# A change to a kernel

A Trainium2 kernel in Tile for eight cores. Each change is traced through the code before it is run; then its result is given, and at the end why.

## The inputs

From the reference program:

~~~python
D_MODEL = 1024
BATCH = 1
SEQ = 2048
DEPTH = 1
CTX_LEN = 256
GRID_W = 64
MIX_WIDTH = D_MODEL
CONV_WIDTH = MIX_WIDTH // 2
RG_WIDTH = MIX_WIDTH - CONV_WIDTH
CONV_K = 31
CONV_PAD = (CONV_K - 1) // 2
RG_CONV_K = 4
RG_PAD_L = RG_CONV_K // 2
RG_PAD_R = RG_CONV_K - 1 - RG_PAD_L
RG_HEADS = 8
RG_HEAD_DIM = RG_WIDTH // RG_HEADS
RG_C = 8.0
FFN_DIM = ((11 * D_MODEL // 4 + 127) // 128) * 128
FFN_CONV_K = 3
N_MOD = 6
LN_EPS = 1e-5
DEEPNORM_ALPHA = (2.0 * DEPTH) ** 0.25
DEEPNORM_BETA = (8.0 * DEPTH) ** -0.25
COL_CONV_GATE = CONV_WIDTH
COL_RG_X = 2 * CONV_WIDTH
COL_RG_GATE = 2 * CONV_WIDTH + RG_WIDTH
IN_COLS = 2 * CONV_WIDTH + 2 * RG_WIDTH
kernel_name = "hybrid_conformer_rglru_dit_trunk"
~~~

The reference program's inputs, by name, type and shape, before any split over the cores:

~~~text
x: bfloat16 [1, 2048, 1024]
c: bfloat16 [1, 1024]
ctx: bfloat16 [1, 256, 1024]
c_ctx: bfloat16 [1024]
w_ada: bfloat16 [1, 1024, 6144]
b_ada: bfloat16 [1, 6144]
w_in: bfloat16 [1, 1024, 2048]
conv_w: bfloat16 [1, 31, 512]
conv_b: bfloat16 [1, 512]
conv_ln_g: bfloat16 [1, 512]
conv_ln_b: bfloat16 [1, 512]
rg_conv_w: bfloat16 [1, 4, 512]
rg_conv_b: bfloat16 [1, 512]
rg_wa: bfloat16 [1, 2, 8, 64, 64]
rg_ba: bfloat16 [1, 2, 512]
rg_wx: bfloat16 [1, 2, 8, 64, 64]
rg_bx: bfloat16 [1, 2, 512]
rg_lambda: bfloat16 [1, 2, 512]
w_out: bfloat16 [1, 1024, 1024]
ln1_g: bfloat16 [1, 1024]
ln1_b: bfloat16 [1, 1024]
ffn_up: bfloat16 [1, 1024, 5632]
ffn_dw: bfloat16 [1, 3, 3, 5632]
ffn_dw_b: bfloat16 [1, 5632]
ffn_down: bfloat16 [1, 2816, 1024]
ln2_g: bfloat16 [1, 1024]
ln2_b: bfloat16 [1, 1024]
~~~

## The kernel

This version passes the check below. Parts that the changes do not touch are left out, as marked.

~~~python
from concourse import bass, mybir
from concourse.libnrt import PhysicalAddress, get_dma_mask_from_physical, logical_to_physical_core_id
from concourse.masks import make_identity
BF = mybir.dt.bfloat16
F32 = mybir.dt.float32
A = mybir.ActivationFunctionType
O = mybir.AluOpType
E = mybir.EngineType
G = [list(range(8))]
ALPHA = 2.0 ** 0.25
EPS = 1e-5
DBG = None
def input_shard_spec():
    s8 = ("core_a", "core_b", "hbm")
    return {
        "x": (None, s8, None),
        "ctx": (None, s8, None),
        "conv_w": (None, None, s8),
        "conv_b": (None, s8),
        "rg_conv_w": (None, None, s8),
        "rg_conv_b": (None, s8),
        "rg_wa": (None, None, s8, None, None),
# ... lines 23 to 27 left out
def kernel(tc, ins, outs):
    nc = tc.nc
    with tc.manual_schedule(engines={E.PE, E.Activation, E.DVE, E.Pool}):
        body(tc, nc, ins, outs[0])
def body(tc, nc, ins, out):
    def dbg(name, ap):
        if DBG is None:
            return
        d = nc.dram_tensor(name, list(ap.shape), ap.dtype)
        nc.sync.dma_start(out=d[tuple(slice(None) for _ in ap.shape)], in_=ap)
        DBG.append(name)
    def xchg(dst, items):
        with tc.collective(replica_groups=G, shared_outs=[dst], sems=1) as cc:
            (r,) = cc.sems
            tot = 0
            for o, i, form, pat, sizes in items:
                tot += cc.remote_dma_broadcast_einops(o, i, remote_sem=r, sizes=sizes, **{form: pat})
            cc.wait_inc(r, tot, acquire=[dst])
    def a2a(dst, o, i):
        xchg(dst, [(o, i, "rearrange", "R p S c -> S p R c", None)])
    def gather(dst, o, i):
        xchg(dst, [(o, i, "repeat", "R p f -> S p R f", None)])
# ... lines 50 to 54 left out
    ):
        def bank(i, dt=F32, shape=None):
            return pp.tile(shape or [128, 512], dt, name=f"pb{i}", tag=f"pb{i}")
        def hold(ap):
            nc.vector.memset(ap, 0.0)
        ident = cp.tile([128, 128], BF, name="ident")
        make_identity(nc, ident[:])
        eps = cp.tile([128, 1], F32, name="eps")
        nc.vector.memset(eps[:], EPS)
        ones_bd = cp.tile([128, 128], BF, name="ones_bd")
# ... lines 65 to 67 left out
        id64 = cp.tile([128, 64], BF, name="id64")
        nc.vector.tensor_tensor(id64[:], ident[:, 0:64], ident[:, 64:128], O.add)
        id32 = cp.tile([128, 32], BF, name="id32")
        nc.vector.tensor_tensor(id32[:], id64[:, 0:32], id64[:, 32:64], O.add)
        WU = cp.tile([128, 8, 704], BF, name="WU")
        DW = cp.tile([128, 6, 9, 32], BF, name="DW")
        DWB = cp.tile([128, 4, 6], F32, name="DWB")
        P3c = cp.tile([128, 32], F32, name="P3c")
        A2 = cp.tile([128, 8, 4], F32, name="A2")
        A2f = A2[:].rearrange("p r b -> p (r b)")
        LT = cp.tile([128, 2, 1024], BF, name="LT")
        LTd = LT[:, :, 0:512]
        h2s = cp.tile([128, 2, 8, 128], BF, name="h2s")
        xr1 = cp.tile([128, 2, 1024], BF, name="xr1")
        A2b = cp.tile([128, 32], BF, name="A2b")
        junk = cp.tile([128, 1], F32, name="junk")
        def warm(func):
            nc.scalar.activation(junk[:], eps[:], func)
        def heat(n, bs):
            for i in range(n):
                mm(bank(bs[i % 2])[:], lhsT=ident[:], rhs=ident[:].unsqueeze(1).to_broadcast([128, 4, 128]), start=True, stop=True)
        with tc.sbuf_pool(name="mix", bufs=1) as mp:
            cin = mp.tile([128, 2, 8], BF, name="cin")
# ... lines 91 to 93 left out
            wadaA = mp.tile([128, 8, 256], BF, name="wadaA")
            nc.sync.dma_start(out=wadaA[:], in_=wada_src[:, :, bass.ds(pid * 256, 256)])
            PbA = mp.tile([2, 128], BF, name="PbA")
# ... lines 97 to 99 left out
            x_sb = mp.tile([128, 2, 1024], BF, name="x_sb", tag="x_sb")
# ... lines 101 to 105 left out
            ctx_sb = mp.tile([32, 1024], BF, name="ctx_sb")
            nc.scalar.dma_start(out=ctx_sb[:], in_=ins["ctx"][0])
            warm(A.Silu)
            win = [mp.tile([128, 8, 512], BF, name=f"win{i}", tag=f"win{i}") for i in range(4)]
            win_src = ins["w_in"][0].rearrange("(k p) n -> p k n", p=128)
            def load_win(i, n):
                c0 = 256 * n
                nc.sync.dma_start(
                    out=win[i][:, :, c0 : c0 + 256], in_=win_src[:, :, 512 * i + c0 : 512 * i + c0 + 256]
                )
            load_win(2, 0)
            P1 = mp.tile([40, 128], BF, name="P1")
# ... lines 118 to 125 left out
            XL = mp.tile([128, 2056], BF, name="XL")
            XC = mp.tile([128, 264], BF, name="XC")
# ... lines 128 to 131 left out
            U = mp.tile([128, 8, 158], BF, name="U")
            nc.gpsimd.memset(U[0:64, 0, 0:15], 0.0)
            nc.gpsimd.memset(U[64:128, 7, 143:158], 0.0)
            A1 = mp.tile([128, 8, 4], F32, name="A1")
            YC = mp.tile([128, 8, 128], BF, name="YC")
            YH = mp.tile([128, 8, 128], BF, name="YH")
# ... lines 138 to 142 left out
            def send(dsts, items):
                r, tot = next(sems), 0
                for o, i, form, pat, sizes in items:
                    tot += cc.remote_dma_broadcast_einops(o, i, remote_sem=r, sizes=sizes, **{form: pat})
                cc.wait_inc(r, tot, acquire=dsts)
            def send_a2a(dst, o, i):
                send([dst], [(o, i, "rearrange", "R p S c -> S p R c", None)])
            def send_gather(dst, i):
                send([dst], [(dst, i, "repeat", "R p f -> S p R f", None)])
            WA = mp.tile([128, 2, 128], BF, name="WA")
            nc.vector.memset(WA[:], 0.0)
            WAc = mp.tile([128, 2, 64], BF, name="WAc")
            wadaB = mp.tile([128, 8, 512], BF, name="wadaB", tag="wadaB")
            P3 = mp.tile([32, 128], BF, name="P3")
            P3a = mp.tile([4, 128], BF, name="P3a")
            P2 = mp.tile([9, 2, 352], BF, name="P2")
            PB = mp.tile([6, 128], BF, name="PB")
            nc.gpsimd.memset(PB[:], 0.0)
            def load_wadaB():
                nc.vector.tensor_copy(wadaB[:, 0, 0:512:256], rx[:, 7, 0:2])
                for n in range(2):
                    c0 = 256 * n
                    nc.sync.dma_start(
                        out=wadaB[:, :, c0 : c0 + 256], in_=wada_src[:, :, bass.ds(2048 + c0 + pid * 512, 256)]
                    )
                nc.sync.dma_start(
                    out=P3a[:],
                    in_=ins["b_ada"][:, bass.ds(2048 + pid * 512, 512)].rearrange("o (m n) -> (o m) n", m=4),
                )
            def load_params():
                hold(P3[0:8, 0:2])
                for i, nm in enumerate(["ln1_g", "ln1_b"]):
                    nc.sync.dma_start(out=P3[8 * i : 8 * i + 8, :], in_=ins[nm][0, :].rearrange("(k p) -> k p", p=128))
                for i, nm in enumerate(["conv_ln_g", "conv_ln_b"]):
                    nc.sync.dma_start(
                        out=P3[16 + 8 * i : 24 + 8 * i, :].rearrange("r (q c) -> r q c", q=2),
                        in_=ins[nm][0, :].rearrange("(r c) -> r c", c=64).unsqueeze(1).to_broadcast([8, 2, 64]),
                    )
                nc.sync.dma_start(
                    out=P2[:],
                    in_=ins["ffn_dw"][0].rearrange("a b (g c) -> (a b) g c", g=2)[:, :, bass.ds(pid * 352, 352)],
                )
                for g in range(2):
                    b_src = ins["ffn_dw_b"]
                    nc.sync.dma_start(
                        out=PB[3 * g : 3 * g + 2, :],
                        in_=b_src[0, bass.ds(2816 * g + pid * 352, 256)].rearrange("(i c) -> i c", c=128),
                    )
                    nc.sync.dma_start(
                        out=PB[3 * g + 2 : 3 * g + 3, 0:96], in_=b_src[:, bass.ds(2816 * g + 256 + pid * 352, 96)]
                    )
            wo_src = ins["w_out"][0].rearrange("(r p) d -> p r d", p=64)
            WO = {}
            def load_wo(i, t):
                WO[i] = mp.tile([128, 4, 1024], BF, name=f"WO{i}", tag=t)
                hold(WO[i][:, 0, 0:2])
                for q in range(2):
                    nc.sync.dma_start(out=WO[i][64 * q : 64 * q + 64], in_=wo_src[:, 4 * i : 4 * i + 4, :])
            up_src = ins["ffn_up"][0].rearrange("(k p) (g n) -> p k g n", p=128, g=2)
            def load_late():
                hold(WU[:, 0, 0:704:64])
                for g in range(2):
                    for c0, n, d0 in ((0, 256, 256 * g), (256, 64, 512 + 64 * g), (320, 32, 640 + 32 * g)):
                        nc.sync.dma_start(out=WU[:, :, d0 : d0 + n], in_=up_src[:, :, g, bass.ds(pid * 352 + c0, n)])
                hold(LT[:, :, 0])
                for i, nm in enumerate(["ln1_g", "ln1_b"]):
                    nc.sync.dma_start(out=LT[:, i, :], in_=ins[nm][:, :].to_broadcast([128, 1024]))
            cc16 = mp.tile([128, 2, 8], BF, name="cc16")
            nc.scalar.activation(cc16[:], cin[:], A.Silu)
            ptb = bank(3, BF, [128, 1024])
            nc.tensor.transpose(ptb[:, 0:2], PbA[:], ident[0:2, 0:2])
            bA = mp.tile([128, 2], F32, name="bA")
            nc.vector.tensor_copy(bA[:], ptb[:, 0:2])
            a1p = bank(4)
            for m in range(2):
                for j in range(8):
# ... lines 219 to 225 left out
            a1 = mp.tile([128, 4], F32, name="a1")
# ... lines 227 to 238 left out
            A1f = A1[:].rearrange("p r (b c) -> p (r b) c", b=2)
            warm(A.Softplus)
            xT = mp.tile([128, 8, 2, 128], BF, name="xT")
            ctxT = mp.tile([128, 8, 32], BF, name="ctxT")
            for q in range(2):
                tp = bank(q, BF, [128, 8, 128])
                for k in range(8):
                    nc.tensor.transpose(tp[:, k, :], x_sb[:, q, 128 * k : 128 * k + 128], ident[:])
                for h in range(2):
                    nc.vector.tensor_copy(xT[:, :, h, 64 * q : 64 * q + 64], tp[:, :, 64 * h : 64 * h + 64])
            tpc = bank(2, BF, [128, 8, 128])
            for k in range(8):
                nc.tensor.transpose(tpc[:, k, 0:32], ctx_sb[:, 128 * k : 128 * k + 128], ident[0:32, 0:32])
            nc.vector.tensor_copy(ctxT[:], tpc[:, :, 0:32])
            hT = mp.tile([128, 8, 2, 144], BF, name="hT")
# ... lines 254 to 260 left out
            ctm = mp.tile([128, 8, 32], BF, name="ctm")
            nc.gpsimd.tensor_tensor(ctm[:], ctxT[:], A1f[:, 8:16, 1:2].to_broadcast([128, 8, 32]), O.mult)
            for h in range(2):
# ... lines 264 to 268 left out
                )
            pt1 = bank(5, BF, [128, 1024])
            nc.tensor.transpose(pt1[:, 0:40], P1[:], ident[0:40, 0:40])
            P1c = mp.tile([128, 40], F32, name="P1c")
            nc.vector.tensor_copy(P1c[:], pt1[:, 0:40])
            CW = mp.tile([128, 2, 64], BF, name="CW")
            for p in range(2):
                for o in range(2):
                    sl = slice(64 * o, 64 * o + 64)
                    c = 31 + 2 * p + o
                    nc.vector.tensor_scalar(CW[sl, p, :], id64[sl, :], P1c[sl, c : c + 1], None, O.mult)
            sp = mp.tile([128, 4], F32, name="sp")
            nc.scalar.activation(sp[:, 0:1], P1c[:, 39:40], A.Softplus, scale=-1.0)
            warm(A.Tanh)
            nc.vector.tensor_scalar(sp[:, 1:2], sp[:, 0:1], -4.0, None, O.mult)
            nc.vector.tensor_scalar(sp[:, 2:3], sp[:, 0:1], 4.0, None, O.mult)
            hb2 = mp.tile([128, 2], F32, name="hb2")
            nc.vector.tensor_scalar(hb2[:], P1c[:, 37:39], 0.5, None, O.mult)
            for d in range(2):
                sl = slice(64 * d, 64 * d + 64)
                nc.vector.tensor_copy(WA[sl, :, sl], WAc[sl])
            ax = mp.tile([128, 2, 1024], BF, name="ax")
            nc.vector.tensor_scalar(ax[:], x_sb[:], ALPHA, None, O.mult)
            CD = mp.tile([128, 31, 64], BF, name="CD")
            P1h = mp.tile([128, 31], F32, name="P1h")
            nc.vector.tensor_scalar(P1h[:], P1c[:, 0:31], 0.5, None, O.mult)
            nc.gpsimd.tensor_tensor(
                CD[:],
                id64[:].unsqueeze(1).to_broadcast([128, 31, 64]),
                P1h[:].unsqueeze(2).to_broadcast([128, 31, 64]),
                O.mult,
            )
            for n in range(5):
                mm(bank(6 + n % 2)[:], lhsT=ident[:], rhs=x_sb[:, 0, 0:512], start=True, stop=True)
            rx = mp.tile([128, 8, 144], BF, name="rx")
            for g, (s0, n) in enumerate(((0, 3), (3, 3), (6, 2))):
                ps = bank(g)
                pv = ps[:, 0:432].rearrange("p (s c) -> p s c", s=3)
                for s in range(n):
                    w0 = 64 * (s0 + s)
                    for k in range(8):
                        for h in range(2):
                            mm(
                                pv[64 * h : 64 * h + 64, s, :],
                                lhsT=win[2][:, k, w0 : w0 + 64],
                                rhs=hT[:, k, h, :],
                                start=k == 0,
                                stop=k == 7,
                            )
                nc.scalar.copy(rx[:, s0 : s0 + n, :], pv[:, 0:n, :])
            pat = "R (h p) S c -> S p R h c"
            send(
                [XL[:], XC[:]],
                [
                    (
                        t[64 * o : 64 * o + 64, 2 - o : n + 2 - o].rearrange("p (R h c) -> p R h c", R=8, h=2),
                        rx[:, :, c0 : c0 + cn],
                        "rearrange",
                        pat,
                        {"h": 2},
                    )
                    for o in range(2)
                    for t, n, c0, cn in ((XC, 256, 128, 16), (XL, 2048, 0, 128))
                ],
            )
            load_wadaB()
            hold(win[3][:, 0, 0:512:256])
            load_win(3, 0)
            load_wo(2, "win2")
            load_win(3, 1)
            us = mp.tile([128, 8, 128], BF, name="us")
            tg = mp.tile([128, 8, 128], BF, name="tg")
            def proj_h(w, half, b, mid=None):
                ps = bank(b).rearrange("p (s c) -> p s c", s=4)
                for s in range(4):
                    if s == 2 and mid is not None:
                        mid()
                    w0 = 64 * (4 * half + s)
                    for k in range(8):
                        for h in range(2):
                            mm(
                                ps[64 * h : 64 * h + 64, s, :],
                                lhsT=win[w][:, k, w0 : w0 + 64],
                                rhs=hT[:, k, h, 0:128],
                                start=k == 0,
                                stop=k == 7,
                            )
                return ps
            def cg(half, mid=None):
                ps = proj_h(1, half, 4 + half, mid)
                nc.scalar.activation(tg[:, 4 * half : 4 * half + 4, :], ps, A.Tanh, scale=0.5)
            def cv(half, mid):
                ps = proj_h(0, half, (6, 5)[half], mid)
                sl = slice(4 * half, 4 * half + 4)
                nc.vector.scalar_tensor_tensor(us[:, sl, :], tg[:, sl, :], 1.0, ps, O.add, O.mult)
            pgate = {}
            def gate_mm(half):
                pg = bank((6, 5)[half]).rearrange("p (s c) -> p s c", s=4)
                for s in range(4):
                    w0 = 64 * (4 * half + s)
                    for k in range(8):
                        for q in range(2):
                            mm(
                                pg[64 * q : 64 * q + 64, s, :],
                                lhsT=win[3][:, k, w0 : w0 + 64],
                                rhs=hT[:, k, :, 64 * q : 64 * q + 64],
                                start=k == 0,
                                stop=k == 7,
                            )
                pgate[half] = pg
            L = 2304
            xr = mp.tile([128, L], BF, name="xr")
            ta = mp.tile([128, L], F32, name="ta")
            av = mp.tile([128, L], F32, name="av")
            u1 = mp.tile([128, L], BF, name="u1")
            hs = mp.tile([128, L], BF, name="hs")
            chunks = [(0, 256)] + [(256 + 512 * c, 512) for c in range(4)]
            A2s, TI = {}, {}
            def rg_conv(c):
                c0, n = chunks[c]
                src, t0, T = (XC, 0, 256) if c0 == 0 else (XL, c0 - 256, 2048)
                pc = bank((0, 1, 0, 1, 3)[c])
                for p in range(2):
                    f = src[:, t0 + 2 * p : t0 + 2 * p + n]
                    e = T - t0 + 2 * p
                    b = src[:, e - n : e][:, ::-1]
                    mm(pc[0:64, 0:n], lhsT=CW[:, p, :], rhs=f, start=p == 0, stop=p == 1)
                    mm(pc[64:128, 0:n], lhsT=CW[:, p, :], rhs=b, start=p == 0, stop=p == 1)
                sl = slice(c0, c0 + n)
                nc.vector.tensor_scalar(xr[:, sl], pc[:, 0:n], P1c[:, 36:37], None, O.add)
            def rg_a2(c):
                c0, n = chunks[c]
                sl = slice(c0, c0 + n)
                a2 = A2s[c] = mp.tile([128, 512], F32, name="a2", bufs=2)
                nc.gpsimd.tensor_tensor(a2[:, 0:n], av[:, sl], av[:, sl], O.mult)
            def rg_gates(c, now=True):
                c0, n = chunks[c]
                sl = slice(c0, c0 + n)
                pa = bank((2, 3, 2, 0, 2)[c])
                px = bank((7, 4, 7, 1, 7)[c])
                mm(pa[:, 0:n], lhsT=WA[:, 0, :], rhs=xr[:, sl], start=True, stop=True)
                mm(px[:, 0:n], lhsT=WA[:, 1, :], rhs=xr[:, sl], start=True, stop=True)
                nc.scalar.activation(ta[:, sl], pa[:, 0:n], A.Tanh, scale=0.5, bias=hb2[:, 0:1])
                ti = TI[c] = mp.tile([128, 512], BF, name="ti", bufs=3)
                nc.scalar.activation(ti[:, 0:n], px[:, 0:n], A.Tanh, scale=0.5, bias=hb2[:, 1:2])
                nc.scalar.activation(av[:, sl], ta[:, sl], A.Exp, scale=sp[:, 1:2], bias=sp[:, 1:2])
                if now:
                    rg_a2(c)
                nc.scalar.activation(ta[:, sl], ta[:, sl], A.Tanh, scale=sp[:, 2:3], bias=sp[:, 2:3])
            def rg_u(c):
                c0, n = chunks[c]
                sl = slice(c0, c0 + n)
                nc.vector.scalar_tensor_tensor(u1[:, sl], TI[c][:, 0:n], 1.0, xr[:, sl], O.add, O.mult)
                nc.vector.scalar_tensor_tensor(ta[:, sl], A2s[c][:, 0:n], 1.0, ta[:, sl], O.add, O.mult)
            def rg_scan(c):
                c0, n = chunks[c]
                sl = slice(c0, c0 + n)
                sq = mp.tile([128, 512], BF, name="sq", bufs=5)
                nc.scalar.activation(sq[:, 0:n], ta[:, sl], A.Sqrt, scale=0.25)
                e = nc.vector if c < 2 else nc.gpsimd
                e.tensor_tensor(u1[:, sl], u1[:, sl], sq[:, 0:n], O.mult)
                init = 0.0 if c0 == 0 else hs[:, c0 - 1 : c0]
                nc.vector.tensor_tensor_scan(hs[:, sl], av[:, sl], u1[:, sl], init, O.mult, O.add)
            cps = []
            def conv_taps(k0, k1):
                if not cps:
                    cps.extend([bank(3), bank(4)])
                for k in range(k0, k1):
                    for h in range(2):
                        for q in range(2):
                            mm(
                                cps[h][64 * q : 64 * q + 64, :],
                                lhsT=CD[64 * h : 64 * h + 64, k, :],
                                rhs=U[64 * h : 64 * h + 64, :, 64 * q + k : 64 * q + k + 64],
                                start=k == 0,
                                stop=k == 30,
                            )
            def ada2():
                pb = bank(3, BF, [128, 1024])
                nc.tensor.transpose(pb[:, 32:36], P3a[:], ident[0:4, 0:4])
                a2p = bank(5)
                for m in range(4):
                    for j in range(8):
                        mm(
                            a2p[:, m : m + 1],
                            lhsT=wadaB[:, j, 128 * m : 128 * m + 128],
                            rhs=cc16[:, 0:1, j],
                            start=j == 0,
                            stop=j == 7,
                        )
                P3b = mp.tile([128, 4], F32, name="P3b")
                nc.vector.tensor_copy(P3b[:], pb[:, 32:36])
                a2c = mp.tile([128, 4], F32, name="a2c")
                nc.vector.tensor_tensor(a2c[:], a2p[:, 0:4], P3b[:], O.add)
                send_gather(A2[:], a2c[:])
            G1r = mp.tile([128, 1024], BF, name="G1r")
            G2r = cp.tile([128, 1024], BF, name="G2r")
            def bcast_row(o, c0, bs):
                for e in range(2):
                    pg = bank(bs[e])
                    for k in range(4):
                        c = c0 + 4 * e + k
                        mm(
                            pg[:, 128 * k : 128 * k + 128],
                            lhsT=A2b[:, c : c + 1].to_broadcast([128, 128]),
                            rhs=ident[:],
                            start=True,
                            stop=True,
                        )
                    nc.scalar.copy(o[:, 512 * e : 512 * e + 512], pg[:])
            def fold(e, i, j):
                e.tensor_tensor(WO[i][:, j], WO[i][:, j], G1r[:], O.mult)
            DWc = cp.tile([128, 6, 10], F32, name="DWc")
            DWn = cp.tile([128, 6], F32, name="DWn")
            dwp = []
            def dw_a():
                P2x = mp.tile([9, 2, 128], BF, name="P2x")
                nc.vector.tensor_copy(P2x[:, 0, :].rearrange("p (g c) -> p g c", g=2), P2[:, :, 256:320])
                for g in range(2):
                    for o in range(2):
                        c0 = 64 * (1 - g) + 32 * o
                        nc.vector.tensor_copy(P2x[:, 1, c0 : c0 + 32], P2[:, g, 320:352])
                return P2x
            def dw_in(P2x):
                pb = bank(7, BF, [128, 1024])
                dwp.append(pb)
                blocks = [P2[:, 0, 0:128], P2[:, 0, 128:256], P2[:, 1, 0:128], P2[:, 1, 128:256], P2x[:, 0, :], P2x[:, 1, :]]
                for b in range(6):
                    nc.tensor.transpose(pb[:, 10 * b : 10 * b + 9], blocks[b], ident[0:9, 0:9])
                nc.tensor.transpose(pb[:, 64:70], PB[:], ident[0:6, 0:6])
                nc.tensor.transpose(pb[:, 96:128], P3[:], ident[0:32, 0:32])
            def dw_out():
                pb = dwp[0]
                nc.vector.tensor_copy(DWc[:, :, 0:9], pb[:, 0:60].rearrange("p (b r) -> p b r", r=10)[:, :, 0:9])
                nc.vector.tensor_copy(DWn[:], pb[:, 64:70])
                nc.vector.tensor_copy(P3c[:], pb[:, 96:128])
            def u_halo():
                nc.vector.tensor_copy(U[64:128, :, 0:15], U[0:64, :, 128:143])
                nc.vector.tensor_copy(U[0:64, :, 143:158], U[64:128, :, 15:30])
                nc.vector.tensor_copy(U[0:64, 1:8, 0:15], U[64:128, 0:7, 128:143])
                nc.vector.tensor_copy(U[64:128, 0:7, 143:158], U[0:64, 1:8, 15:30])
            cg(0)
            cg(1, lambda: (rg_conv(0), rg_conv(1), rg_gates(0)))
            cv(0, lambda: (rg_gates(1), rg_u(0), rg_conv(2), rg_conv(3)))
            rg_gates(2)
            rg_u(1)
            rg_conv(4)
            cv(1, lambda: rg_gates(3, False))
            send_a2a(U[:], U[:, :, 15:143], us[:])
            rg_a2(3)
            rg_gates(4)
            rg_u(2)
            ada2()
            gate_mm(0)
            u_halo()
            load_params()
            load_wo(3, "win1")
            load_wo(0, "win0")
            load_wo(1, "wadaB")
            rg_u(3)
            conv_taps(0, 8)
            nc.vector.tensor_copy(A2b[:], A2f)
            rg_u(4)
            warm(A.Sqrt)
            for c in range(5):
                rg_scan(c)
            bcast_row(G1r[:], 0, (0, 1))
            conv_taps(8, 31)
            warm(A.Gelu_apprx_tanh)
            gate = mp.tile([128, 8, 128], BF, name="gate")
            nc.scalar.activation(gate[:, 0:4, :], pgate[0], A.Gelu_apprx_tanh)
            fold(nc.gpsimd, 3, 0)
            yv = mp.tile([128, 8, 2, 64], BF, name="yv")
            for h in range(2):
                nc.scalar.activation(
                    yv[:, :, h, :], cps[h][:].rearrange("p (s t) -> p s t", s=8), A.Identity, bias=P1c[:, 35:36]
                )
            send_a2a(YC[:], YC[:], yv[:].rearrange("p s h t -> p s (h t)"))
            ysq = mp.tile([128, 8, 128], BF, name="ysq")
            hsum = mp.tile([128, 8, 128], BF, name="hsum")
            fw = hs[:, 256:L].rearrange("p (b sh q t) -> p b sh q t", b=2, sh=8, q=2)
            bw = hs[:, 256:L][:, ::-1].rearrange("p (b sh q t) -> p b sh q t", b=2, sh=8, q=2)
            P2x = dw_a()
            for b in range(2):
                ph = bank(b)
                for q in range(2):
                    mm(ph[64 * q : 64 * q + 64, :], lhsT=ident[:, 0:64], rhs=fw[:, b, :, q, :], start=True, stop=False)
                for q in range(2):
                    mm(ph[64 * q : 64 * q + 64, :], lhsT=ident[:, 64:128], rhs=bw[:, b, :, q, :], start=False, stop=True)
                nc.vector.tensor_copy(hsum[:, 4 * b : 4 * b + 4, :], ph[:].rearrange("p (s c) -> p s c", s=4))
            send_a2a(YH[:], YH[:], hsum[:])
            block.__exit__(None, None, None)
            gate_mm(1)
            nc.scalar.activation(gate[:, 4:8, :], pgate[1], A.Gelu_apprx_tanh)
            fold(nc.gpsimd, 3, 1)
            for j in (3, 2, 1):
                fold(nc.gpsimd, 1, j)
            for j in range(2):
                fold(nc.vector, 2, j)
            nc.vector.tensor_tensor(ysq[:], YC[:], YC[:], O.mult)
            st = bank(2)
            for r in range(8):
                mm(st[:, 0:128], lhsT=ones_bd[:], rhs=YC[:, r, :], start=r == 0, stop=r == 7)
            m2 = mp.tile([128, 128], F32, name="m2")
            nc.scalar.activation(m2[:], st[:, 0:128], A.Square)
            warm(A.Sqrt)
            st2 = bank(7)
            for r in range(8):
                mm(st2[:, 0:128], lhsT=ones_bd[:], rhs=ysq[:, r, :], start=r == 0, stop=r == 7)
            yrg = mp.tile([128, 8, 128], BF, name="yrg")
            for half in range(2):
                sl = slice(4 * half, 4 * half + 4)
                nc.vector.tensor_tensor(yrg[:, sl], YH[:, sl], gate[:, sl], O.mult)
            load_late()
            var = mp.tile([128, 128], F32, name="var")
            nc.vector.scalar_tensor_tensor(var[:], m2[:], -1.0, st2[:, 0:128], O.mult, O.add)
            nc.scalar.activation(var[:], var[:], A.Sqrt, bias=eps[:])
            warm(A.Silu)
            for j in range(2, 4):
                fold(nc.vector, 2, j)
            t1p = [[bank(0), bank(1)], [bank(3), bank(4)]]
            for q in range(2):
                for dh in range(2):
                    mm(
                        t1p[q][dh][:],
                        lhsT=ident[:],
                        rhs=ax[:, q, 512 * dh : 512 * dh + 512],
                        start=True,
                        stop=False,
                        skip_group_check=True,
                    )
            def w_out(r, last=False):
                y = yrg if r >= 8 else ycv
                for dh in range(2):
                    for q in range(2):
                        mm(
                            t1p[q][dh][:],
                            lhsT=y[64 * q : 64 * q + 64, r % 8, :],
                            rhs=WO[r // 4][64 * q : 64 * q + 64, r % 4, 512 * dh : 512 * dh + 512],
                            start=False,
                            stop=last,
                            skip_group_check=True,
                        )
            for r in (8, 9, 12, 10, 11, 13):
                w_out(r)
            dw_in(P2x)
            dw_out()
            rsb = mp.tile([128, 128], BF, name="rsb")
            with nc.allow_low_precision(reason="the factor multiplies a bf16 operand"):
                nc.vector.reciprocal(rsb[:], var[:])
            for j in range(2, 4):
                fold(nc.vector, 3, j)
            nm = mp.tile([128, 128], BF, name="nm")
            nc.vector.scalar_tensor_tensor(nm[:], st[:, 0:128], -1.0, rsb[:], O.mult, O.mult)
            yn = mp.tile([128, 8, 128], BF, name="yn")
            ycv = mp.tile([128, 8, 128], BF, name="ycv")
            for r0 in range(0, 8, 2):
                sl = slice(r0, r0 + 2)
                nc.vector.tensor_tensor(yn[:, sl], YC[:, sl], rsb[:].unsqueeze(1).to_broadcast([128, 2, 128]), O.mult)
                nc.vector.tensor_tensor(yn[:, sl], yn[:, sl], nm[:].unsqueeze(1).to_broadcast([128, 2, 128]), O.add)
            for r in range(8):
                nc.scalar.activation(
                    ycv[:, r, :], yn[:, r, :], A.Silu, scale=P3c[:, 16 + r : 17 + r], bias=P3c[:, 24 + r : 25 + r]
                )
            warm(A.Sqrt)
            for j in range(2):
                w_out(14 + j)
            for i, j in ((0, 0), (0, 1), (0, 2), (0, 3), (1, 0)):
                fold(nc.vector, i, j)
            dbg("ycv", ycv[:])
            dbg("yrg", yrg[:])
            hg = cp.tile([128, 8], F32, name="hg")
            hb = cp.tile([128, 8], F32, name="hb")
            nc.vector.scalar_tensor_tensor(hg[:], A2f[:, 16:24], 1.0, P3c[:, 0:8], O.add, O.mult)
            nc.vector.scalar_tensor_tensor(hb[:], A2f[:, 16:24], 1.0, P3c[:, 8:16], O.add, O.mult)
            nc.vector.tensor_tensor(hb[:], hb[:], A2f[:, 8:16], O.add)
            for sg in range(4):
                for i in range(4):
                    p = 32 * ((i + sg) % 4)
                    nc.gpsimd.tensor_copy(DWB[p : p + 32, sg, :], DWn[32 * i : 32 * i + 32, :])
            for r in range(8):
                w_out(r, r == 7)
            bst = cp.tile([128, 2, 2, 6], F32, name="bst")
            mv = cp.tile([128, 2, 2], F32, name="mv")
            sd = cp.tile([128, 2, 3], F32, name="sd")
            xh = cp.tile([128, 2, 1024], BF, name="xh")
            def stats(q):
                for dh in range(2):
                    nc.vector.bn_stats(bst[:, q, dh, :], t1p[q][dh][:])
                nc.vector.bn_aggr(mv[:, q, :], bst[:, q])
                nc.scalar.activation(sd[:, q, 0:1], mv[:, q, 1:2], A.Sqrt, bias=eps[:])
            def inv(q):
                nc.vector.reciprocal(sd[:, q, 1:2], sd[:, q, 0:1])
                nc.vector.scalar_tensor_tensor(sd[:, q, 2:3], mv[:, q, 0:1], -1.0, sd[:, q, 1:2], O.mult, O.mult)
            def norm(q):
                nc.scalar.activation(xh[:, q, 512:1024], t1p[q][1][:], A.Identity, scale=sd[:, q, 1:2], bias=sd[:, q, 2:3])
                nc.vector.tensor_scalar(xh[:, q, 0:512], t1p[q][0][:], sd[:, q, 1:2], sd[:, q, 2:3], O.mult, O.add)
            def h2_out(q):
                tp = [bank(b, BF, [128, 5, 128]) for b in ((2, 5), (6, 7))[q]]
                for k in range(8):
                    nc.tensor.transpose(tp[k // 5][:, k % 5, :], xh[:, q, 128 * k : 128 * k + 128], ident[:])
                for k in range(8):
                    o, i = h2s[:, q, k, :], tp[k // 5][:, k % 5, :]
                    if k >= 5:
                        nc.scalar.activation(o, i, A.Identity, scale=hg[:, k : k + 1], bias=hb[:, k : k + 1])
                    else:
                        nc.vector.tensor_scalar(o, i, hg[:, k : k + 1], hb[:, k : k + 1], O.mult, O.add)
            bcast_row(G2r[:], 24, (6, 7))
            stats(0)
            inv(0)
            norm(0)
            h2_out(0)
            stats(1)
            heat(8, (0, 1))
            inv(1)
            norm(1)
            h2_out(1)
        with tc.sbuf_pool(name="ffn", bufs=1) as fp:
            HH = [fp.tile([128, 8, 512], BF, name="H2", tag="H2", bufs=4) for _ in range(4)]
            order = (0, 2, 1, 3)
            H2 = {}
            def h2_gather(n):
                i = order[n]
                v = HH[n][:].rearrange("p R (k c) -> p R k c", k=8)
                H2[i] = v
                xchg(v, [(v, h2s[:, i % 2, :, 64 * (i // 2) : 64 * (i // 2) + 64], "repeat", "R p k t -> S p R k t", None)])
            h2_gather(0)
            z = [fp.tile([128, 34, 66], BF, name=f"z{b}") for b in range(5)]
            zs = fp.tile([128, 18, 66], BF, name="zs")
            for t in z:
                nc.gpsimd.memset(t[:, 0, :], 0.0)
                nc.gpsimd.memset(t[:, 33, :], 0.0)
                nc.gpsimd.memset(t[:, :, 0:1], 0.0)
                nc.gpsimd.memset(t[:, :, 65:66], 0.0)
            nc.gpsimd.memset(zs[:], 0.0)
            for n in range(1, 4):
                h2_gather(n)
            for b in range(6):
                nc.gpsimd.tensor_tensor(
                    DW[:, b],
                    id32[:].unsqueeze(1).to_broadcast([128, 9, 32]),
                    DWc[:, b, 0:9].unsqueeze(2).to_broadcast([128, 9, 32]),
                    O.mult,
                )
            nc.vector.tensor_scalar(LT[:], LT[:], ALPHA, None, O.mult)
            for q in range(2):
                nc.gpsimd.tensor_tensor(xr1[:, q], xh[:, q], LT[:, 0, :], O.mult)
                nc.gpsimd.tensor_tensor(xr1[:, q], xr1[:, q], LT[:, 1, :], O.add)
            XR = fp.tile([128, 4, 512], BF, name="XR")
            for h in range(2):
                for e in range(2):
                    n = 2 - h
                    nc.sync.dma_start(
                        out=XR[64 * e : 64 * e + 64, 2 * h : 2 * h + n],
                        in_=xr1[64 * h : 64 * h + 64, 0:n, 512 * e : 512 * e + 512],
                    )
            for s in range(2):
                for e in range(4):
                    nc.sync.dma_start(
                        out=XR[32 * e : 32 * e + 32, 3, 256 * s : 256 * s + 256],
                        in_=xr1[64 + 32 * s : 96 + 32 * s, 1, 256 * e : 256 * e + 256],
                    )
            act = [fp.tile([128, 8, 256], BF, name=f"act{b}") for b in range(3)]
            actR = [fp.tile([128, 8, 256], BF, name=f"actR{b}") for b in range(3)]
            WD = fp.tile([128, 3, 8, 1024], BF, name="WD")
            zero = fp.tile([128, 32], BF, name="zero")
            nc.gpsimd.memset(zero[:], 0.0)
            warm(A.Gelu_apprx_tanh)
            nb = [0]
            def up(n, b, nbanks=8):
                i = order[n]
                ps = bank(nb[0] % nbanks)
                nb[0] += 1
                if b < 5:
                    for k in range(8):
# ... lines 744 to 749 left out
                        )
                    nc.scalar.copy(z[b][:, 1 + i : 33 : 4, 1:65], ps[:].rearrange("p (R t) -> p R t", R=8))
                    return
                for k in range(8):
                    for g in range(2):
                        for rg in range(2):
# ... lines 756 to 762 left out
                            )
                nc.scalar.copy(zs[:, 1 + i : 17 : 4, 1:65], ps[:, 0:256].rearrange("p (R t) -> p R t", R=4))
            acu = fp.tile([128, 2048], F32, name="acu")
            acg = fp.tile([128, 2048], F32, name="acg")
            def tap_args(acc, b, tap):
                dy, dx = divmod(tap, 3)
                src = z[b][:, dy : dy + 32, dx : dx + 64]
                return acc[:].rearrange("p (r t) -> p r t", t=64), src, DWc[:, b, tap : tap + 1]
            def tap_v(acc, b, tap, first=False):
                o, src, w = tap_args(acc, b, tap)
                if first:
                    nc.vector.tensor_scalar(o, src, w, None, O.mult)
                else:
                    nc.vector.scalar_tensor_tensor(o, src, w, o, O.mult, O.add)
            def tap_p(tap, first=False):
                o, src, w = tap_args(acu, 0, tap)
                if first:
                    nc.scalar.activation(o, src, A.Copy, scale=w)
                else:
                    pr = fp.tile([128, 32, 64], BF, name="pr", bufs=2)
                    nc.scalar.activation(pr[:], src, A.Copy, scale=w)
                    nc.gpsimd.tensor_tensor(o, o, pr[:], O.add)
            def fold_wd(x0, x1):
                for x in range(x0, x1):
                    nc.vector.tensor_tensor(WD[:, x // 8, x % 8], WD[:, x // 8, x % 8], G2r[:], O.mult)
            def load_wd(b):
                if b == 0:
                    nc.sync.dma_start(out=WD[:, 0], in_=wd_src[0:128])
                    return
                for p in range(4):
                    i = (p + 3 * (pid // 2)) % 4
                    if b == 2:
                        i = i % 3
                    nc.sync.dma_start(out=WD[32 * p : 32 * p + 32, b], in_=wd_src[bass.ds(128 * b + i * 32, 32)])
# ... lines 797 to 831 left out
            ge0 = fp.tile([128, 2048], BF, name="ge0")
            def tile_mm(ps, sg, i, zt, zg, db, tap, r0):
                dy, dx = divmod(tap, 3)
                p, q = 32 * ((i + sg) % 4), 32 * zg
                mm(
                    ps[sg][p : p + 32, :],
                    lhsT=DW[q : q + 32, db, tap, :],
                    rhs=zt[q : q + 32, r0 + dy : r0 + dy + 8, dx : dx + 64],
                    start=tap == 0,
                    stop=tap == 8,
                )
            def conv(b):
                ps = [bank(4 + i) for i in range(4)]
                for tap in range(9):
                    for sg in range(4):
                        for i in range(4):
                            tile_mm(ps, sg, i, z[b], i, b, tap, 8 * sg)
                return ps
            def rest(gate):
                ps = [bank(4 + i) for i in range(4)]
                for sg in range(4):
                    p = 32 * ((3 + sg) % 4)
                    mm(ps[sg][p : p + 32, :], lhsT=zero[p : p + 32, :], rhs=z[4][p : p + 32, 0:8, 0:64], start=True, stop=True)
                for tap in range(9):
                    for sg in range(4):
                        for i in range(2):
                            tile_mm(ps, sg, i, z[4], 2 * gate + i, 4, tap, 8 * sg)
                        tile_mm(ps, sg, 2, zs, 2 * (1 - gate) + sg // 2, 5, tap, 8 * (sg % 2))
                return ps
            def gelu(pg, b, sg):
                ge = fp.tile([128, 512], BF, name="ge", bufs=8)
                nc.scalar.activation(ge[:], pg[sg][:], A.Gelu_apprx_tanh, bias=DWB[:, sg, 3 + b : 4 + b])
                return ge
            def gmul(pu, b, sg, ge):
                nc.vector.scalar_tensor_tensor(
                    act[b][:, 2 * sg : 2 * sg + 2, :].rearrange("p c t -> p (c t)"),
                    pu[sg][:],
                    DWB[:, sg, b : b + 1],
                    ge[:],
                    O.add,
                    O.mult,
                )
# ... lines 874 to 880 left out
            up(3, 3, 4)
            nc.scalar.activation(ge0[:], acg[:], A.Gelu_apprx_tanh, bias=DWn[:, 3:4])
            pur = rest(0)
            fold_wd(20, 24)
# ... lines 885 to 901 left out
            def piece(i):
                return (i, 0, 64, 2) if i < 3 else (3, 32 * (i - 3), 32, 4)
            def down(i, b, first=False, last=False):
                row, t0, nt, parts = piece(i)
                w = 1024 // parts
                if first:
                    dn[i] = bank(i)[:, 0:w]
                    x0 = 256 * (i - 3) if i >= 3 else 0
                    mm(dn[i], lhsT=ident[:], rhs=XR[:, row, x0 : x0 + w], start=True, stop=False, skip_group_check=True)
# ... lines 911 to 920 left out
            def finish(i):
# ... lines 922 to 925 left out
                bs = fp.tile([128, 4, 6], F32, name="bs", bufs=2)
                v2 = fp.tile([128, 4], F32, name="v2", bufs=2)
# ... lines 928 to 933 left out
                nc.vector.bn_aggr(v2[:, 0:2], bs[:, 0:parts])
                nc.scalar.activation(v2[:, 2:3], v2[:, 1:2], A.Sqrt, bias=eps[:])
                fs = fp.tile([128, w], BF, name=f"fs{w}", bufs=2)
                ft = fp.tile([128, w], F32, name="ft")
# ... lines 938 to 940 left out
                if parts == 2:
                    FN = HH[i][:]
                else:
                    FN = HH[3][:, 4 * i - 12 : 4 * i - 8].rearrange("p a (b f) -> p (a b) f", b=2)
# ... lines 945 to 968 left out
            def send1():
                n = cc.remote_dma_broadcast_einops(
                    actR[1][:], act[1][:], remote_sem=cc.sems[5], rearrange="R p S c -> S p R c"
                )
                cc.wait_inc(cc.sems[5], n, acquire=[actR[1][:]])
# ... lines 974 to 997 left out
~~~

## The check

Each version is built for the chip and then run in the instruction-level simulator with its race detector on. The run must end, and the outputs must be finite and agree with the reference within bounds. A version can fail by a data race, a semaphore race, a deadlock, NaN or inf, wrong values, a read of memory that it has not written, or a refusal by the build. The simulator fills memory that was never written with NaN and refuses most reads of bytes that still belong to an earlier tile. Tile gives a tile its slot at its first write; tiles of one tag take their slots in the order in which the code first writes them, while other ready work may be reordered; a deadlock over slots is found when the kernel is built.

## Change 1, to the kernel above

~~~diff
--- before.py
+++ after.py
@@ -362,9 +362,11 @@
                 sl = slice(4 * half, 4 * half + 4)
                 nc.vector.scalar_tensor_tensor(us[:, sl, :], tg[:, sl, :], 1.0, ps, O.add, O.mult)
             pgate = {}
-            def gate_mm(half):
-                pg = bank((6, 5)[half]).rearrange("p (s c) -> p s c", s=4)
-                for s in range(4):
+            def gate_mm(half, part):
+                if part == 0:
+                    pgate[half] = bank((6, 5)[half]).rearrange("p (s c) -> p s c", s=4)
+                pg = pgate[half]
+                for s in range(2 * part, 2 * part + 2):
                     w0 = 64 * (4 * half + s)
                     for k in range(8):
                         for q in range(2):
@@ -375,7 +377,6 @@
                                 start=k == 0,
                                 stop=k == 7,
                             )
-                pgate[half] = pg
             L = 2304
             xr = mp.tile([128, L], BF, name="xr")
             ta = mp.tile([128, L], F32, name="ta")
@@ -519,7 +520,7 @@
             rg_gates(4)
             rg_u(2)
             ada2()
-            gate_mm(0)
+            gate_mm(0, 0)
             u_halo()
             load_params()
             load_wo(3, "win1")
@@ -534,9 +535,8 @@
                 rg_scan(c)
             bcast_row(G1r[:], 0, (0, 1))
             conv_taps(8, 31)
+            gate_mm(0, 1)
             warm(A.Gelu_apprx_tanh)
-            gate = mp.tile([128, 8, 128], BF, name="gate")
-            nc.scalar.activation(gate[:, 0:4, :], pgate[0], A.Gelu_apprx_tanh)
             fold(nc.gpsimd, 3, 0)
             yv = mp.tile([128, 8, 2, 64], BF, name="yv")
             for h in range(2):
@@ -544,6 +544,8 @@
                     yv[:, :, h, :], cps[h][:].rearrange("p (s t) -> p s t", s=8), A.Identity, bias=P1c[:, 35:36]
                 )
             send_a2a(YC[:], YC[:], yv[:].rearrange("p s h t -> p s (h t)"))
+            gate = mp.tile([128, 8, 128], BF, name="gate")
+            nc.scalar.activation(gate[:, 0:4, :], pgate[0], A.Gelu_apprx_tanh)
             ysq = mp.tile([128, 8, 128], BF, name="ysq")
             hsum = mp.tile([128, 8, 128], BF, name="hsum")
             fw = hs[:, 256:L].rearrange("p (b sh q t) -> p b sh q t", b=2, sh=8, q=2)
@@ -555,37 +557,41 @@
                     mm(ph[64 * q : 64 * q + 64, :], lhsT=ident[:, 0:64], rhs=fw[:, b, :, q, :], start=True, stop=False)
                 for q in range(2):
                     mm(ph[64 * q : 64 * q + 64, :], lhsT=ident[:, 64:128], rhs=bw[:, b, :, q, :], start=False, stop=True)
-                nc.vector.tensor_copy(hsum[:, 4 * b : 4 * b + 4, :], ph[:].rearrange("p (s c) -> p s c", s=4))
+                nc.scalar.copy(hsum[:, 4 * b : 4 * b + 4, :], ph[:].rearrange("p (s c) -> p s c", s=4))
             send_a2a(YH[:], YH[:], hsum[:])
             block.__exit__(None, None, None)
-            gate_mm(1)
-            nc.scalar.activation(gate[:, 4:8, :], pgate[1], A.Gelu_apprx_tanh)
+            dw_in(P2x)
             fold(nc.gpsimd, 3, 1)
             for j in (3, 2, 1):
                 fold(nc.gpsimd, 1, j)
-            for j in range(2):
-                fold(nc.vector, 2, j)
+            fold(nc.vector, 2, 0)
+            dw_out()
+            fold(nc.vector, 2, 1)
             nc.vector.tensor_tensor(ysq[:], YC[:], YC[:], O.mult)
             st = bank(2)
             for r in range(8):
                 mm(st[:, 0:128], lhsT=ones_bd[:], rhs=YC[:, r, :], start=r == 0, stop=r == 7)
             m2 = mp.tile([128, 128], F32, name="m2")
+            warm(A.Sqrt)
             nc.scalar.activation(m2[:], st[:, 0:128], A.Square)
-            warm(A.Sqrt)
+            gate_mm(1, 0)
             st2 = bank(7)
             for r in range(8):
                 mm(st2[:, 0:128], lhsT=ones_bd[:], rhs=ysq[:, r, :], start=r == 0, stop=r == 7)
+            gate_mm(1, 1)
+            fold(nc.vector, 2, 2)
             yrg = mp.tile([128, 8, 128], BF, name="yrg")
-            for half in range(2):
+            def yrg_half(half):
                 sl = slice(4 * half, 4 * half + 4)
                 nc.vector.tensor_tensor(yrg[:, sl], YH[:, sl], gate[:, sl], O.mult)
+            yrg_half(0)
             load_late()
             var = mp.tile([128, 128], F32, name="var")
             nc.vector.scalar_tensor_tensor(var[:], m2[:], -1.0, st2[:, 0:128], O.mult, O.add)
             nc.scalar.activation(var[:], var[:], A.Sqrt, bias=eps[:])
+            nc.scalar.activation(gate[:, 4:8, :], pgate[1], A.Gelu_apprx_tanh)
             warm(A.Silu)
-            for j in range(2, 4):
-                fold(nc.vector, 2, j)
+            fold(nc.vector, 2, 3)
             t1p = [[bank(0), bank(1)], [bank(3), bank(4)]]
             for q in range(2):
                 for dh in range(2):
@@ -609,32 +615,36 @@
                             stop=last,
                             skip_group_check=True,
                         )
-            for r in (8, 9, 12, 10, 11, 13):
+            for r in range(8, 16):
                 w_out(r)
-            dw_in(P2x)
-            dw_out()
             rsb = mp.tile([128, 128], BF, name="rsb")
             with nc.allow_low_precision(reason="the factor multiplies a bf16 operand"):
                 nc.vector.reciprocal(rsb[:], var[:])
-            for j in range(2, 4):
-                fold(nc.vector, 3, j)
             nm = mp.tile([128, 128], BF, name="nm")
             nc.vector.scalar_tensor_tensor(nm[:], st[:, 0:128], -1.0, rsb[:], O.mult, O.mult)
             yn = mp.tile([128, 8, 128], BF, name="yn")
             ycv = mp.tile([128, 8, 128], BF, name="ycv")
-            for r0 in range(0, 8, 2):
+            def yn_pair(r0):
                 sl = slice(r0, r0 + 2)
                 nc.vector.tensor_tensor(yn[:, sl], YC[:, sl], rsb[:].unsqueeze(1).to_broadcast([128, 2, 128]), O.mult)
                 nc.vector.tensor_tensor(yn[:, sl], yn[:, sl], nm[:].unsqueeze(1).to_broadcast([128, 2, 128]), O.add)
+            yrg_half(1)
+            fold(nc.vector, 3, 2)
+            yn_pair(0)
+            fold(nc.vector, 3, 3)
+            yn_pair(2)
+            fold(nc.vector, 0, 0)
+            fold(nc.vector, 0, 1)
+            yn_pair(4)
+            fold(nc.vector, 0, 2)
+            yn_pair(6)
+            fold(nc.vector, 0, 3)
+            fold(nc.vector, 1, 0)
             for r in range(8):
                 nc.scalar.activation(
                     ycv[:, r, :], yn[:, r, :], A.Silu, scale=P3c[:, 16 + r : 17 + r], bias=P3c[:, 24 + r : 25 + r]
                 )
             warm(A.Sqrt)
-            for j in range(2):
-                w_out(14 + j)
-            for i, j in ((0, 0), (0, 1), (0, 2), (0, 3), (1, 0)):
-                fold(nc.vector, i, j)
             dbg("ycv", ycv[:])
             dbg("yrg", yrg[:])
             hg = cp.tile([128, 8], F32, name="hg")
~~~

### Trace

1. The diff, hunk by hunk.
- Hunk 1: `gate_mm(half, part)` takes two positions `s` per call. The bank (6 or 5) is claimed when `part == 0` and stored in `pgate[half]`.
- Hunk 2: the trailing `pgate[half] = pg` goes.
- Hunk 3: `gate_mm(0, 0)` replaces `gate_mm(0)`.
- Hunk 4: `gate_mm(0, 1)` follows `conv_taps(8, 31)`. The tile `gate` and its first Gelu leave that place.
- Hunk 5: they reappear after the YC send.
- Hunk 6, first part: `hsum` is evacuated from banks 0 and 1 by `nc.scalar.copy`. `dw_in`/`dw_out` (bank 7) move ahead of `st2` (bank 7). The Sqrt warm-up swaps with the Square.
- Hunk 6, second part: `gate_mm(1, 0)` and `gate_mm(1, 1)` surround `st2`. `yrg` is written by `yrg_half(0)` here and by `yrg_half(1)` later. The Gelu of `gate[:, 4:8]` moves after the Sqrt of `var`, and folds 2,2 and 2,3 are re-placed.
- Hunk 7: the `w_out` loop becomes `range(8, 16)`. The `yn` loop becomes `yn_pair`, interleaved with `yrg_half(1)` and the folds 3,2, 3,3, 0,0 to 0,3 and 1,0. The old `w_out(14 + j)` loop goes.

2. Split `gate_mm`, half 0. Part 0 runs s = 0, 1 with w0 = 0, 64; part 1 runs s = 2, 3 with w0 = 128, 192. Each s has k = 0..7 and q = 0, 1, so all 64 matmuls of the old call remain. Does anything claim bank 6 between the parts? The code there uses bank 3 (`conv_taps`; `ada2` took 3 and 5 earlier), bank 4, and banks 0 and 1 (`bcast_row(G1r[:], 0, (0, 1))`). Bank 6 is next claimed by `bcast_row(G2r[:], 24, (6, 7))`. Could a `start` in part 1 spoil part 0? By the Trainium skill's PSUM page it clears bits, not data, over the bank in the quadrants written; each (s, q) group finishes its eight k before the next s starts. The two q groups interleave, but they sit on partitions 0-63 and 64-127, which are different quadrants. Closed.

3. Half 1: w0 = 256, 320 in part 0 and 384, 448 in part 1, in bank 5. The previous bank 5 tile is `a2p`, last read by the `a2c` addition in `ada2`, long before. `win[3]` is in its own tag `win3`; the `load_wo` calls reuse win2, win1, win0 and wadaB, so its bytes survive until the late matmuls. `hT` is not rebound. Closed.

4. Bank 7. The tile of `dw_in` is written by nine PE... the count first: six block transposes, then PB, then P3, which makes eight. `dw_out` reads it on DVE after `fold(nc.vector, 2, 0)`. `st2 = bank(7)` gets the slot only after those reads. Can this cycle? PE meets `dw_in`, `st`, `gate_mm(1, 0)`, `st2`; DVE meets fold 2,0, `dw_out`, fold 2,1, `ysq`. `dw_out` needs only `dw_in`, and `dw_in` needs `P2x` from the earlier `dw_a()` plus P2, PB and P3, all issued by `load_params()`. `st2` then needs `ysq`, which follows `dw_out` on DVE. No cycle.

5. ACT order: `yv`, Gelu of `gate[:, 0:4]`, two `hsum` copies, Sqrt warm-up, Square, Sqrt of `var`, Gelu of `gate[:, 4:8]`, Silu. The first Gelu waits for `gate_mm(0, 1)`, already ahead of the `ph` matmuls on PE. The copies read fp32 PSUM and write bf16 SBUF, which ScalarE may do. `var` comes from DVE after `yrg_half(0)`, which needs YH and `gate[:, 0:4]`, both supplied earlier. Banks 0 and 1 pass from `ph` to `t1p` once ACT has copied. Nothing waits backwards.

6. Who writes `yrg` before `w_out` reads it? Under Tile, dependencies follow the order in which the code emits accesses. The emitted sequence is: `yrg = mp.tile(...)`, `yrg_half(0)` writing `yrg[:, 0:4]`, then `load_late()`, `var`, the `t1p` seeds, then
`for r in range(8, 16): w_out(r)`,
then `rsb`, `nm`, and only then `yrg_half(1)`.
In the body, `y = yrg if r >= 8 else ycv` and `lhsT=y[64 * q : 64 * q + 64, r % 8, :]`. First trip r = 8 reads `yrg[:, 0]`, and r = 11 reads `yrg[:, 3]`; both are written. At r = 12 the index is 12 % 8 = 4, so `yrg[:, 4]` is read; r = 15 reads `yrg[:, 7]`. The sole writer of `yrg[:, 4:8]` is `yrg_half(1)`, emitted later.

7. Could Tile place `yrg_half(1)` first? That write comes after the read in emission, so the link is write-after-read: DVE is held until PE has read. PE is also in the manual schedule, so its order is as written. The previous version emitted both halves of `yrg` before the `w_out` calls; the diff delayed the second half but did not delay r = 12..15. The bytes are 128 partitions x 4 x 128 bf16 in a tile of its own tag with no earlier tile of that name, so no earlier write supplies them. The read is of unwritten memory on every schedule.

8. The folds have the same order problem. r = 14 reads `WO[3][:, 2]` and r = 15 reads `WO[3][:, 3]`, while `fold(nc.vector, 3, 2)` and `fold(nc.vector, 3, 3)` are emitted after them. Those two rows enter `t1p` without the `G1r` factor. Rows 12 and 13 are right, folded on Pool beforehand, and rows 8 to 11 have folds 2,0 to 2,3 beforehand. This alone would give finite wrong values, but it comes behind step 7.

9. The rest. `ycv` is reached only for r < 8, in `w_out(r, r == 7)`, after its definition. The folds number sixteen still: 3,0, 3,1 and 1,3, 1,2, 1,1 on Pool, the other eleven on DVE. `yn_pair` covers 0, 2, 4, 6, each before the ACT Silu. `P3c` is written by the earlier `dw_out`. These hold.

10. Weighing. The first fault is the matmul for r = 12, dh = 0, q = 0, whose `lhsT` is `yrg[0:64, 4, :]`, never written at that point. It does not depend on timing. Left unrefused, the NaN filling would pass through `t1p` into the norm, so NaN is the second reading; the unfolded rows 14 and 15 rank below. No slot cycle or race was found ahead of it. The forecast is a failure by a read of memory never written.

Verdict before the run: it reads memory that it has not written, or goes out of bounds (chance of passing: 2 in 100).

### Result

The version read memory that it had not written, or went out of bounds.

~~~text
concourse.bass_interp.WorkerFailure: Worker process crashed during simulation: 1 (exit code 1), 2 (exit code 1), 3 (exit code 1), 4 (exit code 1), 5 (exit code 1), 6 (exit code 1), 7 (exit code 1), 8 (exit code 1)
Worker 1 raised RuntimeError: Attempt to read data for sbuf tensor yrg_1256 (id: 97) accessed memory that's uninitialized
(The other workers' errors are in this exception's `raised`, and on stderr.)
~~~

## Trying a fix

Step 6 found this fault: yrg_1256 (id 97) is the tile `yrg`, whose columns 4 to 7 `w_out(12)` to `w_out(15)` read before `yrg_half(1)` is emitted. All eight workers fail alike. Step 8's unfolded `WO[3]` rows 2 and 3 need the same cure.

~~~diff
--- before.py
+++ after.py
@@ -616,5 +616,5 @@
                             skip_group_check=True,
                         )
-            for r in range(8, 16):
+            for r in range(8, 12):
                 w_out(r)
             rsb = mp.tile([128, 128], BF, name="rsb")
@@ -630,7 +630,11 @@
                 nc.vector.tensor_tensor(yn[:, sl], yn[:, sl], nm[:].unsqueeze(1).to_broadcast([128, 2, 128]), O.add)
             yrg_half(1)
+            for r in range(12, 14):
+                w_out(r)
             fold(nc.vector, 3, 2)
+            w_out(14)
             yn_pair(0)
             fold(nc.vector, 3, 3)
+            w_out(15)
             yn_pair(2)
             fold(nc.vector, 0, 0)
~~~

Rows 8 to 11 need only `yrg_half(0)` and folds 2,0 to 2,3. Rows 12 to 15 now follow `yrg_half(1)`, and 14 and 15 follow their folds. All sixteen `w_out` calls remain, and no space is added. PE now waits for DVE there, but `gate[:, 4:8]` rests on `gate_mm(1, 1)`, earlier on PE, so no cycle appears. The remaining risk is a fault in the moved bank 5 or bank 7 work that the crash hid. Chance of passing: 93 in 100.

The patched version passed the check.

The run confirms that unwritten `yrg` is no longer read and that outputs agree with the reference; the patched version was not run on a chip. The patch cures the fault: rows 12 to 15 each follow their gated half, and rows 14 and 15 also their folds. On PE rows 8 to 15 still come one after another with no other PE work between them, but rows 12 to 15 now wait for `yrg_half(1)`, and rows 14 and 15 also wait for their folds. No run tested the fold placement alone.

## Why change 1 failed

The rule is the checker's, that a matmul like this one may not read SBUF never written, and the message reports such a read. Tile takes dependencies from the order of emission, so a write emitted after its reader waits for that reader and cannot supply it. That r = 12 is the exact access is likely; the message prints no index. Before the change, a loop over both halves wrote all of `yrg` ahead of any `w_out`.

A chip would be harmed too: by the code, stale SBUF bytes would be multiplied into `t1p`. Not run.

The trace in hindsight. Steps 6 and 7 decided it and hold; the first run confirms the tensor and the kind of fault.

Step 4 stumbles in "nine PE... the count first", but settles on eight transposes, which is right. Step 9's sixteen folds recount to five on Pool and eleven on DVE, as stated.

Step 8's second fault, rows 14 and 15 unfolded, is real in the failing code and absent from the patched version; the failing run stopped before it could show.

To carry over. When a write is split into halves and moved among other work, find for every reader index the half that supplies it, and check that this half is emitted before the reader; do the same for in-place updates such as the folds.
